# A change to a kernel

A Trainium2 kernel in raw Bass. Each change is traced through the code before it is run; then its result is given, and at the end why.

## The inputs

From the reference program:

~~~python
D_MODEL = 1024
BATCH = 1
SEQ = 512
DEPTH = 2
GRID_W = 64
CTX_LEN = 256
EPS = 1e-6
F32 = jnp.float32
HEAD_DIM = 64
GROUP_W = D_MODEL // 2
D_FF = 256 * ((8 * D_MODEL // 3 + 255) // 256)
N_MOD = 9
NA_HEADS = GROUP_W // HEAD_DIM
NA_WIN_R = 8
NA_WIN_C = 16
NA_QBLK = 16
NA_STRIP = NA_QBLK + NA_WIN_C
SSD_HEADS = GROUP_W // HEAD_DIM
SSD_P = HEAD_DIM
SSD_GROUPS = 2
SSD_STATE = 128
SSD_CONV = 4
SSD_CHUNK = 128
SSD_CONV_CH = GROUP_W + 2 * SSD_GROUPS * SSD_STATE
LRU_W = GROUP_W
LRU_BLOCKS = LRU_W // HEAD_DIM
LRU_BS = LRU_W // LRU_BLOCKS
LRU_CONV = 4
LRU_C = 8.0
DIFF_HEADS = GROUP_W // (2 * HEAD_DIM)
DIFF_QBLK = 128
ROPE_BASE = 10000.0
AB_SPLITS = (GROUP_W, GROUP_W, GROUP_W, GROUP_W, SSD_CONV_CH, 2 * SSD_HEADS)
AB_IN = sum(AB_SPLITS)
CD_SPLITS = (LRU_W, LRU_W, GROUP_W, GROUP_W, GROUP_W)
CD_IN = sum(CD_SPLITS)
kernel_name = 'hybrid_na_ssd_rglru_diffattn_prefix_dit'
~~~

The reference program's inputs, by name, type and shape:

~~~text
x: float32 [1, 512, 1024]
c: float32 [1, 1024]
ctx: float32 [1, 256, 1024]
c_ctx: float32 [1024]
w_mod: float32 [2, 1024, 9216]
b_mod: float32 [2, 9216]
norm_g: float32 [2, 3, 1024]
ffn_w1: float32 [2, 2, 1024, 2816]
ffn_w3: float32 [2, 2, 1024, 2816]
ffn_w2: float32 [2, 2, 2816, 1024]
ab_w_in: float32 [1, 1024, 3088]
ab_w_out: float32 [1, 1024, 1024]
na_q_g: float32 [1, 64]
na_k_g: float32 [1, 64]
na_rpb: float32 [1, 8, 15, 31]
ssd_conv_w: float32 [1, 4, 1024]
ssd_conv_b: float32 [1, 1024]
ssd_dt_bias: float32 [1, 2, 8]
ssd_a_log: float32 [1, 2, 8]
ssd_d: float32 [1, 8]
ssd_norm_g: float32 [1, 512]
cd_w_in: float32 [1, 1024, 2560]
cd_w_out: float32 [1, 1024, 1024]
lru_conv_w: float32 [1, 4, 512]
lru_conv_b: float32 [1, 512]
lru_wa: float32 [1, 2, 8, 64, 64]
lru_ba: float32 [1, 2, 512]
lru_wx: float32 [1, 2, 8, 64, 64]
lru_bx: float32 [1, 2, 512]
lru_lambda: float32 [1, 2, 512]
diff_q_g: float32 [1, 64]
diff_k_g: float32 [1, 64]
diff_lambda: float32 [1, 4, 64]
diff_subln_g: float32 [1, 128]
~~~

## The kernel

This version passes the check below. Parts that the changes do not touch are left out, as marked.

~~~python
from contextlib import ExitStack
import numpy as np
import concourse.bass as bass
import concourse.mybir as mybir
from concourse.alu_op_type import AluOpType as ALU
F32 = mybir.dt.float32
F32R = mybir.dt.float32r
ACT = mybir.ActivationFunctionType
AX = mybir.AxisListType
P = 128
D = 1024
NLAT, NCTX = 512, 256
T = NLAT + NCTX
# ... lines 14 to 20 left out
NT = T // P
TX = T + 16
# ... lines 23 to 60 left out
def build(nc, dr):
    ctx = ExitStack()
    with ctx:
        arena0 = 2048
        def at(name, shape, word, dt=F32):
            return nc.alloc_sbuf_tensor_at(name, shape, dt, offset=arena0 + 4 * word)
# ... lines 67 to 69 left out
        xh, uxh = at("xh", [P, KC, T], w, F32R), at("uxh", [P, KC, TX], w, F32R); w += KC * TX
        XL = w
        xl, uxl = at("xl", [P, KC, T], w, F32R), at("uxl", [P, KC, TX], w, F32R); w += KC * TX
# ... lines 73 to 80 left out
        TB = w
# ... lines 82 to 85 left out
        SQ = w
# ... lines 87 to 91 left out
        M = at("M", [P, 2 * NMT, 2], w); w += 4 * NMT
# ... lines 93 to 96 left out
        eps = at("eps", [P, 1], w); w += 8
# ... lines 98 to 101 left out
        def cst(n):
            return con[:, CCOL[n][0]:CCOL[n][1]]
# ... lines 104 to 120 left out
        pad = [at(f"pad{s}", [P, 774], TB + s * 776) for s in range(2)]
        cb = [at(f"cb{s}", [P, 771], TB + (2 + s) * 776) for s in range(2)]
        sqh, sql = at("sqh", [P, T], TB + 2 * 776, F32R), at("sql", [P, T], TB + 3 * 776, F32R)
        vsa = at("vsa", [P, 6, 512], XH + 4 * TX)
        vsb = at("vsb", [P, 4, 512], XL + 4 * TX)
# ... lines 126 to 128 left out
        nsT += [at(f"nsT{s + 2}", [P, 512], TB + 1792 + s * 512) for s in range(2)]
        rb = at("rb", [P, 8, RPB_RUN], SQ)
        bm = [at(f"bm{s}", [P, 512], TB + s * 512) for s in range(2)]
        namask = at("namask", [P, 3, 256], TB + 1024)
        vst = [at(f"vst{s}", [P, 512], ABX + s * 512) for s in range(2)]
        nst = at("nst", [P, 4, 8], TB + 2816)
# ... lines 135 to 138 left out
        hsa = at("hsa", [P, 6, 512], XH + 4 * TX)
        hsb = at("hsb", [P, 4, 512], XL + 4 * TX)
        hst = [[hsa[:, s, :] for s in range(5)], [hsa[:, 5, :]] + [hsb[:, s, :] for s in range(4)]]
        gy = at("gy", [P, 4, T], VT0)
        SET = (TB, SQ)
# ... lines 144 to 148 left out
        lng, rsg = at("lng", [P, T], TB), at("rsg", [P, T], TB + T)
        vg = [at(f"vg{s}", [P, T], TB + (2 + s) * T) for s in range(2)]
        w = H
        k2 = at("k2", [P, 4, T], w); w += 4 * T
        q2 = at("q2", [P, 4, NLAT], w); w += 4 * NLAT
# ... lines 154 to 158 left out
        hsum, hsuml = at("hsum", [P, 4, NLAT], w), at("hsuml", [P, 4, NLAT], w, F32R)
        xpad = [at(f"xpad{s}", [P, 774], w + s * 776) for s in range(2)] + pad; w += 4 * NLAT
        rope = at("rope", [P, 2, NLAT], w); w += 2 * NLAT
        t2b = at("t2b", [P, NLAT], w); w += NLAT
        assert w <= MR + 3 * D
# ... lines 164 to 174 stand in the diff
            for s_ in shape[1:]:
                n *= s_
            t_ = at(name, shape, fw[0], dt)
            fw[0] += (n + 7) // 8 * 8
            assert fw[0] <= LIMIT, (name, fw[0], LIMIT)
            return t_
        assert FREE <= LIMIT
        wdt, wdh, wdl = small("wdt", [P, P]), small("wdh", [P, P], F32R), small("wdl", [P, P], F32R)
# ... lines 183 to 191 stand in the diff
        par_landed, con_landed, x_landed, out_stored = sem("par_landed"), sem("con_landed"), sem("x_landed"), sem("out_stored")
        raw_landed = [sem("raw_landed0"), sem("raw_landed1")]
        hi_done, lo_done, mm_done = sem("hi_done"), sem("lo_done"), sem("mm_done")
        psum_free = [sem("psum_free0"), sem("psum_free1")]
        h_hi, h_ready = sem("h_hi"), sem("h_ready")
        mini_landed = [sem(f"mini_landed{q}") for q in range(len(MINI_GROUPS))]
        gmini_landed = sem("gmini_landed")
        mini_mm, mini_dot = sem("mini_mm"), sem("mini_dot")
        mod_landed = [sem(f"mod_landed{j}") for j in range(3)]
        mod_dot, mod_prod, mod_sum = sem("mod_dot"), sem("mod_prod"), sem("mod_sum")
        scb0_landed, scb0_ready, scb_landed, scb_ready = (sem("scb0_landed"), sem("scb0_ready"), sem("scb_landed"),
                                                          sem("scb_ready"))
        sc_ready, eps_set, prep_done = sem("sc_ready"), sem("eps_set"), sem("prep_done")
        sq_done, ssq_acc, norm_sum, act_chain, rstd_ready = (sem("sq_done"), sem("ssq_acc"), sem("norm_sum"),
                                                             sem("act_chain"), sem("rstd_ready"))
        u_scaled, u_hi, u_ready, u_read, u_gate = (sem(n) for n in ("u_scaled", "u_hi", "u_ready", "u_read", "u_gate"))
        v_ready, xn_hi, xn_ready, pad_set = sem("v_ready"), sem("xn_hi"), sem("xn_ready"), sem("pad_set")
        fw[0] = FREE
        t1b = [small(f"t1b{s}", [P, NLAT]) for s in range(2)]
        junk = small("junk", [P, P])
        coef = small("coef", [P, 8, 8])
        dl = small("dl", [P, 8])
        dg = small("dg", [P, 4])
        st2 = small("st2", [P, 4, 8])
        hsq, hrs = small("hsq", [P, 3, 16]), small("hrs", [P, 16])
        qg2 = small("qg2", [P, 2])
        fw[0] = FREE
        onq = [at(f"onq{s}", [P, 512], SQ + 2048 + 512 * s) for s in range(2)]
        onq += [small(f"onq{s + 2}", [P, 512]) for s in range(2)]
        wdt_landed, wdt_hi, wdt_lo, dt_mm, dt_copied, dt_turned, dt_abs, dt_exp, dt_set, dve_chain = (
            sem(n) for n in ("wdt_landed", "wdt_hi", "wdt_lo", "dt_mm", "dt_copied", "dt_turned", "dt_abs", "dt_exp", "dt_set", "dve_chain"))
        sql_set, kq_sq, kq_sum, kq_ln, kq_rs, kq_done = (sem(n) for n in ("sql_set", "kq_sq", "kq_sum", "kq_ln", "kq_rs", "kq_done"))
        pad_zero, conv_tap, conv_done, cv_ready = (sem(n) for n in ("pad_zero", "conv_tap", "conv_done", "cv_ready"))
        rb_landed, mask_landed, bm_zero, bm_ready = (sem(n) for n in ("rb_landed", "mask_landed", "bm_zero", "bm_ready"))
        vst_ready = sem("vst_ready")
        vt_done, vs_ready, s_done, nmax_ready, p_ready, pn_ready, tr_done, pt_ready, pv_done, inv_ready = (
            sem(n) for n in ("vt_done", "vs_ready", "s_done", "nmax_ready", "p_ready", "pn_ready", "tr_done", "pt_ready",
                             "pv_done", "inv_ready"))
        cat_hi, na_cat = sem("cat_hi"), sem("na_cat")
        tk_done, tk_ready, acs_mm, tm_set, dend_set, dw_set, xw_ready, st_mm, hm_set, h_set = (
            sem(n) for n in ("tk_done", "tk_ready", "acs_mm", "tm_set", "dend_set", "dw_set", "xw_ready",
                             "st_mm", "hm_set", "h_set"))
        r_mm, d_ready, l_ready, e_ready, m_ready, xdt_ready, y_mm, y_read, gz_done = (
            sem(n) for n in ("r_mm", "d_ready", "l_ready", "e_ready", "m_ready", "xdt_ready", "y_mm", "y_read", "gz_done"))
        cb_set, gsq_done, gn_sum, gn_rs, vg_ready, gcat_hi, ssd_cat = (
            sem(n) for n in ("cb_set", "gsq_done", "gn_sum", "gn_rs", "vg_ready", "gcat_hi", "ssd_cat"))
# ... lines 238 to 248 stand in the diff
        SUM_AT = {(10, 3): 0, (12, 2): 1, (13, 4): 2, (14, 4): 3, (15, 2): 4, (16, 2): 5, (17, 2): 6, (18, 2): 7}
        SWAP_AT = {(13, 5): 0, (14, 5): 1, (15, 6): 2, (16, 4): 3, (17, 1): 4, (18, 0): 5, (19, 0): 6, (19, 6): 7}
        TURN_AT = {(19, 2): 0, (19, 5): 1}
        AB = BASE["ab_in"]
        ABO = BASE["ab_out"]
        NU = 40
        NPR = NU // 2
# ... lines 256 to 276 left out
        def from_banks(buf, a, b):
            banks = buf[:].rearrange("p (h q) -> p h q", h=2)[:, :, 0:T // 2]
            return banks.rearrange("p h (j t) -> p j h t", t=P)[:, a // (2 * P):b // (2 * P)]
        block = ctx.enter_context(nc.Block())
# ... lines 281 to 349 left out
        def _(pe):
# ... lines 351 to 493 left out
            def na_pe():
# ... lines 495 to 508 left out
                def scores(p):
                    if 1 <= p < 17:
                        pe.wait_ge(nmax_ready, 2 * p)
                    if p >= 17:
                        pe.wait_ge(p_ready, 2 * p)
                    heads_ = []
                    for u in (2 * p, 2 * p + 1):
                        h = u % 8
                        hp = slice(64 * (h % 2), 64 * (h % 2) + 64)
                        heads_.append((G[0][:, 512 * (u % 2):512 * (u % 2) + 512], kq[hp, h // 2, :], kq[hp, 4 + h // 2, :]))
                    if p < 16:
                        n = p // 4
                        for bank, kk, qq in heads_:
                            pe.matmul(bank[:, 0:256].rearrange("p (r c) -> p r c", c=32), qq[:, P * n:P * n + P],
                                      strip(kk[:, 0:NLAT], 8, 32, STRIP0[n]), start=True, stop=True)
                        for bank, kk, qq in heads_:
                            pe.matmul(bank[:, 256:512], qq[:, P * n:P * n + P], kk[:, NLAT:T], start=True, stop=True
                                      ).then_inc(s_done, 1)
                    else:
                        for w_ in range(2):
                            for bank, kk, qq in heads_:
                                mm = pe.matmul(bank[:, 256 * w_:256 * w_ + 256], qq[:, NLAT + P * w_:NLAT + P * w_ + P],
                                               kk[:, NLAT:T], start=True, stop=True)
                                if w_ == 1:
                                    mm.then_inc(s_done, 1)
# ... lines 534 to 541 left out
                def values(p):
                    pe.wait_ge(pt_ready, 2 * p + 2)
                    if p >= 2:
                        pe.wait_ge(na_cat, p - 1)
                    for c in range(4):
                        for u in (2 * p, 2 * p + 1):
                            h = u % 8
                            o = NP[64 * (h % 2):64 * (h % 2) + 64, 512 * (p % 2):512 * (p % 2) + 256]
                            if p < 16:
                                g, w_, first, last = (2 * (p // 4) + c if c < 2 else 6 + c), 0, c == 0, c == 3
                            else:
                                g, w_, first, last = 8 + c % 2, c // 2, c % 2 == 0, c % 2 == 1
                            mm = pe.matmul(o[:, P * w_:P * w_ + P], vtile(g)[:, 64 * h:64 * h + 64],
                                           nsT[u % 4][:, P * c:P * c + P], start=first, stop=last)
                    mm.then_inc(pv_done, 1)
# ... lines 557 to 565 left out
            def ssd_pe():
# ... lines 567 to 598 left out
                def prep_y(u):
                    tt, g, st = u // 2, u % 2, u % 2
# ... lines 601 to 618 left out
                def y(u):
                    tt, g, st = u // 2, u % 2, u % 2
# ... lines 621 to 680 left out
            def head_sum(i):
# ... lines 682 to 685 left out
                if i < 4:
                    pe.wait_ge(sql_set, 8 + i + 1)
                    for a, e, _s in SEGS:
                        pe.matmul(NP[:, a:e], blkr[:], sqh[:, a:e], start=True, stop=False)
                        mm = pe.matmul(NP[:, a:e], blkr[:], sql[:, a:e], start=False, stop=True)
                else:
                    pe.wait_ge(kq_sq, 16 + 4 + i + 1)
                    mm = pe.matmul(NP[:, 0:NLAT], cst("blk"), sq[i % 2][:, 0:NLAT], start=True, stop=True)
                mm.then_inc(kq_sum, 1)
            def swap(i):
# ... lines 696 to 700 left out
                src = k2[:, i, 0:NLAT] if i < 4 else q2[:, i - 4, :]
                pe.matmul((B6, B7)[i % 2], cst("swap"), src, start=True, stop=True).then_inc(rope_mm, 1)
            def turn_v(q):
                pe.wait_ge(psum_free[q % 2], (CD + 16 + q) // 2 + 1)
                if q == 0:
                    pe.wait_ge(kq_ln, 16)
                elif q < 3:
                    pe.wait_ge(v2_ready, q)
                else:
                    pe.wait_ge(t2_set, 8)
                for tt in range(NT):
                    mm = pe.transpose((NP, NP, NP, B67)[q][:, P * tt:P * tt + P], vT2[:, q, P * tt:P * tt + P], cst("ident"))
                mm.then_inc(v2_done, 1)
            def cd_in_pe():
                gemm_unnormed(CD, 4, SEGS)
                gemm_staggered(CD + 2, SEGS, 4)
                for c in range(4, CD_IN_T):
                    def under(k):
                        if c in GATES_IN and k in (2, 6):
                            gates(GATES_IN[c], k // 4)
                        if (c, k) in SUM_AT:
                            head_sum(SUM_AT[c, k])
                        if (c, k) in SWAP_AT:
                            swap(SWAP_AT[c, k])
                        if (c, k) in TURN_AT:
# ... lines 726 to 793 stand in the diff
                        if k == KC - 1:
                            mm.then_inc(mm_done, 1)
                for c in range(2, CD_OUT_T):
                    weights_ready(CDO + c, c % 2, (CDO + c) // 2)
# ... lines 798 to 824 left out
        def out_bank(p):
            if p < 16:
                return NP[:, 512 * (p % 2):512 * (p % 2) + P].rearrange("p (r w) -> p r w", w=16)
            return NP[:, 512 * (p % 2):512 * (p % 2) + NCTX]
        @block.scalar
        def _(act):
            chained = [0]
            def chain(ins):
                chained[0] += 1
                ins.then_inc(act_chain, 1)
                act.wait_ge(act_chain, chained[0])
            def split_hi(t, slot, n, nk):
# ... lines 837 to 839 left out
                act.activation(wh[slot][:, 0:nk * P], raw[slot][:, 0:nk * P], ACT.Copy).then_inc(hi_done, 1)
# ... lines 841 to 848 left out
            def sum_mod(it, j, more):
                act.wait_ge(mod_prod, it * 3 + (j + 1))
                act.activation(mraw[:, j, :], mraw[:, j, :], ACT.Copy,
                               accum_out=M[:, bass.ds(it * 3 + (24 + j), 1), 1:2].rearrange("p a s -> p (a s)")
# ... lines 853 to 859 left out
            def up(b, hb, look, mods, ns, unnormed_first):
                def pair(i, nk, late=None, late_more=True, now=None, more=True):
                    split_hi(i * 2 + (b + 2), 0, i + (b // 2 + 1), nk)
                    act.wait_ge(mm_done, i * 2 + (b + 1))
                    if not (isinstance(i, int) and i == 0 and b == 0):
                        act.wait_ge(psum_free[1], i + b // 2)
                    up_out, up_in = (by_block(g1s[:, 0:T]), from_banks(G[0], 0, T)) if ns == T else (g1s[:, 0:ns], G[0][:, 0:ns])
                    act.activation(up_out, up_in, ACT.Silu).then_inc(psum_free[0], 1)
# ... lines 868 to 977 left out
            def ab_in_act():
# ... lines 979 to 987 left out
                def silu_conv(i):
                    act.wait_ge(conv_done, i + 1)
                    for a, e, o in ((0, NLAT, 0), (NLAT, T, 3)):
                        ins = act.activation(cv[:, i, a:e], cb[i % 2][:, a + o:e + o], ACT.Silu,
                                             bias=pr("scb")[:, i:i + 1])
# ... lines 993 to 1034 left out
            def na_act():
# ... lines 1036 to 1038 left out
                def expo(u):
# ... lines 1040 to 1042 left out
                    st = nst[:, u % 4, :]
# ... lines 1044 to 1068 left out
            def ssd_act():
# ... lines 1070 to 1076 left out
                for u in range(12):
                    st = u % 2
# ... lines 1079 to 1097 left out
            def cd_in_act():
# ... lines 1099 to 1106 left out
                def add_bias(i):
                    act.wait_ge(conv_done, 8 + i + 1)
                    for a, e, o in ((0, NLAT, 0), (NLAT, T, 3)):
                        ins = act.activation(xc[:, i, a:e], cb[i % 2][:, a + o:e + o], ACT.Identity,
                                             bias=pr("lcb")[:, i:i + 1])
# ... lines 1112 to 1132 left out
                def gates(p_):
                    for d in range(2):
                        for g, (dst, bias) in enumerate(((lR, "lba"), (lI, "lbx"))):
# ... lines 1136 to 1138 left out
                            act.activation(dst[d][:], (NP, B67)[g][:, 0:T], ACT.Sigmoid,
                                           bias=pr(bias)[:, 4 * d + p_:4 * d + p_ + 1]).then_inc(gate_sig, 1)
                    for d in range(2):
                        e = 4 * d + p_
                        act.wait_ge(gate_sig, 4 * p_ + 2 * d + 1)
                        act.activation(lA[d][:], lR[d][:], ACT.Exp, scale=coef[:, 6, e:e + 1]).then_inc(lru_a, 1)
                        act.wait_ge(lru_a, 2 * p_ + d + 1)
                        act.activation(lR[d][:], lR[d][:], ACT.Tanh, scale=coef[:, 7, e:e + 1]).then_inc(lru_t, 1)
# ... lines 1147 to 1150 left out
                def hi(p_):
                    act.wait_ge(lru_o, p_ + 1)
                    act.activation(gateh[:, p_, :], hsum[:, p_, :], ACT.Copy).then_inc(lru_hi, 1)
                act.wait_ge(xn_ready, 40)
                act.wait_ge(coef_set, 1)
                for c in range(2, CD_IN_T):
# ... lines 1157 to 1171 left out
                    if c == 6:
                        gates(1)
                        hi(0)
                    if c == 7:
                        root(1)
                    if c == 8:
# ... lines 1178 to 1180 left out
                        hi(1)
# ... lines 1182 to 1186 left out
                    if c == 10:
                        gates(3)
                        squares(2)
                        hi(2)
# ... lines 1191 to 1194 left out
                    if c == 12:
# ... lines 1196 to 1198 left out
                        hi(3)
# ... lines 1200 to 1204 left out
                        copy_v(0)
                        copy_v(1)
            def copy_v(q):
                act.wait_ge(v2_done, q + 1)
                act.activation(vtok[:, :, P * q:P * q + P],
# ... lines 1210 to 1246 stand in the diff
            act.activation(sc[:].rearrange("p k s -> p (k s)"), pr("cc"), ACT.Silu).then_inc(sc_ready, 1)
            act.wait_ge(x_landed, 16)
            for j in range(KC):
                square(j, 0, x[:, j, :], T)
            split_hi(0, 0, 0, KC)
# ... lines 1252 to 1270 left out
            down(CDO, KC, KC, 5, NLAT)
# ... lines 1272 to 1274 left out
        def _(dve):
            chained = [0]
            def chain(ins):
                chained[0] += 1
                ins.then_inc(dve_chain, 1)
                dve.wait_ge(dve_chain, chained[0])
            def split_lo(t, slot, nk):
                dve.wait_ge(hi_done, t + 1)
                dve.tensor_tensor(wl[slot][:, 0:nk * P], raw[slot][:, 0:nk * P],
                                  wh[slot][:, 0:nk * P].bitcast(F32), ALU.subtract).then_inc(lo_done, 1)
            def dot(tile, s, scv, out):
                return dve.scalar_tensor_tensor(B67[:], tile, 1.0, scv[:, s, :], ALU.mult, ALU.mult, accum_out=out)
# ... lines 1287 to 1298 left out
            def up(b, hb, look, mods, ns, unnormed_first):
                first = int(unnormed_first)
                def pair(i, nk):
# ... lines 1302 to 1306 left out
                    dve.wait_ge(psum_free[0], i + (b // 2 + 1))
                    if not (isinstance(i, int) and i == 0 and hb == 0):
                        dve.wait_ge(h_ready, i + hb)
                    if ns == T:
                        dve.tensor_tensor(by_block(hf[:, 0:T]), by_block(g1s[:, 0:T]), from_banks(G[1], 0, T), ALU.mult
                                          ).then_inc(psum_free[1], 1)
                    else:
                        dve.tensor_tensor(hf[:, 0:ns], g1s[:, 0:ns], G[1][:, 0:ns], ALU.mult).then_inc(psum_free[1], 1)
# ... lines 1315 to 1333 left out
            def scale_bank(s, n, ns, out):
                dve.wait_ge(mm_done, FIRST_TILE[n] + s + 1)
                dve.tensor_copy(pb[:, s, :], G[s][:, T:T + 2])
                for src, a, b in late_tokens(G[s], ns):
                    ins = dve.tensor_tensor(out[:, a:b], src, rstd[:, a:b], ALU.mult)
# ... lines 1339 to 1345 left out
            def hidden(n, segs):
                dve.wait_ge(psum_free[1], FIRST_TILE[n] // 2 + 1)
                dve.wait_ge(psum_free[0], FIRST_TILE[n] // 2 + 1)
                for a, b, c in segs:
                    ins = dve.scalar_tensor_tensor(hfu[:, a:b], hfu[:, a:b], pb[:, 1, c:c + 1], g1u[:, a:b], ALU.add, ALU.mult)
# ... lines 1351 to 1358 left out
            def down(d, look, same, n, segs, nn=None):
                for i in range(DOWN // 2):
                    for s in range(2):
# ... lines 1362 to 1364 left out
                        for a, b, c in segs:
# ... lines 1366 to 1370 left out
                            elif segs is SEGS:
                                xv = by_block(x[:, j, a:b])[:, 0]
                                ins = dve.scalar_tensor_tensor(xv, from_banks(G[s], a, b)[:, 0], modG[:, n, j, c:c + 1], xv,
                                                               ALU.mult, ALU.add)
                            else:
                                ins = dve.scalar_tensor_tensor(x[:, j, a:b], G[s][:, a:b], modG[:, n, j, c:c + 1],
# ... lines 1377 to 1428 left out
            def norm(n, segs, between):
                ns = segs[-1][1]
                c0 = (n // 3) * NMT + 3 * KC * (n % 3)
                def rest(j):
                    dve.wait_ge(v_ready, 8 * n + j + 1)
                    dve.wait_ge(xn_hi, 8 * n + j + 1)
                    for a, b, c in segs:
                        ins = dve.scalar_tensor_tensor(xl[:, j, a:b], vn[j % 4][:, a:b], M[:, c0 + j, c:c + 1],
                                                       xh[:, j, a:b].bitcast(F32), ALU.add, ALU.subtract)
                    ins.then_inc(xn_ready, 1)
                def scaled(j):
                    if j >= 4:
                        dve.wait_ge(xn_ready, 8 * n + j - 3)
                    for a, b, c in segs:
                        ins = dve.scalar_tensor_tensor(vn[j % 4][:, a:b], x[:, j, a:b], modA[:, n, j, c:c + 1], rstd[:, a:b],
# ... lines 1444 to 1482 left out
            def ab_in_dve():
# ... lines 1484 to 1490 left out
                def conv(i):
# ... lines 1492 to 1496 left out
                    for k in range(4):
# ... lines 1498 to 1500 left out
                        else:
                            ins = dve.scalar_tensor_tensor(dst[:], src[:, k:k + 771], tap, dst[:], ALU.mult, ALU.add)
# ... lines 1503 to 1506 left out
                for c in range(2, AB_IN_T):
# ... lines 1508 to 1534 left out
                    if c == 12:
                        dve.wait_ge(dt_turned, 1)
                        bias = pr("dtb").unsqueeze(1).to_broadcast([P, NT, 16])
# ... lines 1538 to 1549 left out
            def na_dve():
# ... lines 1551 to 1560 left out
                def biased_max(u):
                    dve.wait_ge(s_done, u + 1)
                    st, bank = nst[:, u % 4, :], G[0][:, 512 * (u % 2):512 * (u % 2) + 512]
# ... lines 1564 to 1574 left out
                def normalise(u):
                    st = nst[:, u % 4, :]
# ... lines 1577 to 1584 left out
                def out_lo(p):
                    dve.wait_ge(cat_hi, p + 1)
                    dve.tensor_tensor(cat_view(xl, p), out_bank(p), cat_view(xh, p).bitcast(F32), ALU.subtract
                                      ).then_inc(na_cat, 1)
# ... lines 1589 to 1596 left out
            def ssd_dve():
# ... lines 1598 to 1621 left out
                def decays(u):
                    tt, g, st = u // 2, u % 2, u % 2
# ... lines 1624 to 1635 left out
                def weights(u):
                    tt, g, st = u // 2, u % 2, u % 2
# ... lines 1638 to 1643 left out
                def read_y(tt):
                    dve.wait_ge(y_mm, 2 * tt + 2)
                    for c in range(4):
                        ins = dve.scalar_tensor_tensor(gy[:, c, P * tt:P * tt + P], cv[:, c, P * tt:P * tt + P],
# ... lines 1648 to 1669 left out
            def cd_consts():
                chain(dve.tensor_scalar(coef[:, 5, :], pr("lam"), -1.0, None, ALU.mult))
                dve.tensor_tensor(coef[:, 0, :], coef[:, 5, :], pr("lam"), ALU.max).then_inc(dl_set, 1)
                for q in range(2):
                    dve.scalar_tensor_tensor(t1b[q][:, 0:64], pr("dlam")[:, 128 * q:128 * q + 64], 1.0,
                                             pr("dlam")[:, 128 * q + 64:128 * q + 128], ALU.mult, ALU.mult,
                                             accum_out=dl[:, q:q + 1]).then_inc(dl_set, 1)
# ... lines 1677 to 1689 left out
            def scale_pad(c):
                dve.wait_ge(mm_done, CD + c + 1)
                dve.tensor_copy(pb[:, c, :], G[c][:, T:T + 2])
                for src, a, b in late_tokens(G[c], T):
                    o = 2 if a == 0 else 5
                    ins = dve.tensor_tensor(xpad[c][:, a + o:b + o], src, rstd[:, a:b], ALU.mult)
# ... lines 1696 to 1702 left out
            def cd_in_dve():
# ... lines 1704 to 1718 left out
                def conv(i):
# ... lines 1720 to 1726 left out
                    for k in range(4):
# ... lines 1728 to 1730 left out
                        else:
                            ins = dve.scalar_tensor_tensor(dst[:], src[:, k:k + 771], tap, dst[:], ALU.mult, ALU.add)
# ... lines 1733 to 1755 left out
                def scan(p_):
                    if p_ == 0:
                        dve.wait_ge(conv_done, 8 + 2)
                    for d in range(2):
# ... lines 1760 to 1762 left out
                        if d == 0:
# ... lines 1764 to 1766 left out
                            dve.tensor_tensor_scan(hsum[:, p_, :], A_[:, 0:NLAT], B_[:, 0:NLAT], X_[:, T - 1:T],
                                                   ALU.mult, ALU.add).then_inc(scan_l, 1)
                        else:
                            dve.tensor_tensor_scan(X_[:, T - 1:NLAT - 1:-1], A_[:, T - 1:NLAT - 1:-1],
                                                   B_[:, T - 1:NLAT - 1:-1], 0.0, ALU.mult, ALU.add).then_inc(scan_c, 1)
                            dve.wait_ge(scan_c, e + 1)
                            dve.tensor_tensor_scan(X_[:, NLAT - 1::-1], A_[:, NLAT - 1::-1], B_[:, NLAT - 1::-1],
                                                   X_[:, NLAT:NLAT + 1], ALU.mult, ALU.add).then_inc(scan_l, 1)
                    dve.wait_ge(scan_l, 2 * p_ + 2)
                    dve.tensor_tensor(hsum[:, p_, :], hsum[:, p_, :], lX[1][:, 0:NLAT], ALU.add).then_inc(lru_h, 1)
                def gated(p_):
                    dve.wait_ge(psum_free[p_ % 2], (CD + 4 + p_) // 2 + 1)
# ... lines 1779 to 1792 left out
                for c in range(2, CD_IN_T):
# ... lines 1794 to 1830 left out
                        lo(3)
                    if 13 <= c < 19:
                        kq_norm(c - 11)
                        rotate(c - 13)
# ... lines 1835 to 1885 stand in the diff
                dve.wait_ge(mini_landed[group(j)], 16 * len(MINI_GROUPS[group(j)]))
                for s in range(2):
                    if q + s:
                        dve.wait_ge(mini_dot, 2 * q + s)
# ... lines 1890 to 1896 left out
            for js, src in ((slice(1, 14, 2), pairs), (slice(0, 15, 2), M), (slice(15, 16), M)):
                n_ = len(range(16)[js])
                chain(dve.tensor_tensor(M[:, js, :], src[:, js, :], pr("bmod")[:, js].unsqueeze(2).to_broadcast([P, n_, 2]),
                                        ALU.add))
# ... lines 1901 to 1917 left out
            down(CDO, KC, KC, 4, LSEG, 5)
# ... lines 1919 to 1921 left out
        def _(pool):
            def add_squares(n, ns):
                for j in range(KC - 1):
# ... lines 1925 to 1927 left out
                    else:
                        pool.wait_ge(ssq_acc, 7 * n + j)
                        pool.tensor_tensor(ssq[:, 0:ns], ssq[:, 0:ns], sq[j % 2][:, 0:ns], ALU.add
# ... lines 1931 to 1936 left out
            def ab_pool():
# ... lines 1938 to 1962 left out
                for u in range(12):
                    tt, g, st = u // 2, u % 2, u % 2
# ... lines 1965 to 2015 left out
    def tiles(w_, cols=None):
# ... lines 2017 to 2102 left out
~~~

## The check

Each version is built for the chip and then run in the instruction-level simulator with its race detector on. The run must end, and the outputs must be finite and agree with the reference within bounds. A version can fail by a data race, a semaphore race, a deadlock, NaN or inf, wrong values, a read of memory that it has not written, or a refusal by the build. The simulator fills memory that was never written with NaN and refuses most reads of bytes that still belong to an earlier tile.

## Change 1, to the kernel above

~~~diff
--- before.py
+++ after.py
@@ -164,11 +164,10 @@
         lruw = [at(f"lruw{q}", [P, FH * P - D], MR + 3 * D + q * FH * P + D) for q in range(6)]
         lR, lA, lI, lX = ([at(f"{n}{d}", [P, T], LR + d * 4 * T + q * T) for d in range(2)]
                           for q, n in enumerate(("lR", "lA", "lI", "lX")))
-        ATT = (TB, XL + 4 * TX)
+        ATT = (TB, XL)
         pr2 = [[at(f"pb{q}{s}", [P, T], ATT[q] + s * T) for s in range(2)] for q in range(2)]
         wb = [at(f"wb{q}", [P, T], ATT[q] + 2 * T) for q in range(2)]
         wtb = [at(f"wtb{q}", [P, T], ATT[q] + 3 * T) for q in range(2)]
-        ovb = [at(f"ovb{s}", [P, 512], TB + s * T) for s in range(2)]
         fw = [FREE]
         def small(name, shape, dt=F32):
             n = 1
@@ -183,9 +182,10 @@
         TH = [P, NT, 16]
         dtu, dte, dts, dt2, dtp, dt, dA, ea = (small(n, TH) for n in ("dtu", "dte", "dts", "dt2", "dtp", "dt", "dA", "ea"))
         acs, tm, dend, cdec = (small(n, TH) for n in ("acs", "tm", "dend", "cdec"))
-        G = [ctx.enter_context(nc.psum_tensor(f"G{s}", [P, 1024], F32)) for s in range(2)]
-        NP = ctx.enter_context(nc.psum_tensor("NP", [P, 1024], F32))
-        B67 = ctx.enter_context(nc.psum_tensor("B67", [P, 1024], F32))
+        banks = ctx.enter_context(nc.psum_tensor("banks", [P, 4096], F32))
+        G = [banks[:, 1024 * s:1024 * s + 1024] for s in range(2)]
+        NP, B67 = banks[:, 2048:3072], banks[:, 3072:4096]
+        SC = [banks[:, 1536 * q:1536 * q + 1536] for q in range(2)]
         B6, B7 = B67[:, 0:512], B67[:, 512:1024]
         def sem(name):
             return ctx.enter_context(nc.semaphore(name))
@@ -238,11 +238,11 @@
         names = ("rope_landed lruw_landed coef_exp coef_set dl_set dl_exp dlam_set dg_set v2_done v2_ready rope_mm "
                  "t1_ready t2_set rope_done gate_mm gate_sig lru_a lru_t lru_a2 lru_m lru_ix lru_q lru_b scan_c scan_l "
                  "lru_h lru_o lru_hi cd_cat s2_done max2_ready p2_ready w_done tr2_done wt_ready pv2_done "
-                 "ss_ready rr_ready onr_done on_done oq_done ov_ready oq_hi cd_cat2")
+                 "ss_ready rr_ready onr_done on_done oq_done oq_hi cd_cat2")
         (rope_landed, lruw_landed, coef_exp, coef_set, dl_set, dl_exp, dlam_set, dg_set, v2_done, v2_ready, rope_mm,
          t1_ready, t2_set, rope_done, gate_mm, gate_sig, lru_a, lru_t, lru_a2, lru_m, lru_ix, lru_q, lru_b, scan_c, scan_l,
          lru_h, lru_o, lru_hi, cd_cat, s2_done, max2_ready, p2_ready, w_done, tr2_done, wt_ready, pv2_done,
-         ss_ready, rr_ready, onr_done, on_done, oq_done, ov_ready, oq_hi, cd_cat2) = (sem(n) for n in names.split())
+         ss_ready, rr_ready, onr_done, on_done, oq_done, oq_hi, cd_cat2) = (sem(n) for n in names.split())
         CD, CDO = BASE["cd_in"], BASE["cd_out"]
         NA2 = 16
         GATES_IN = {4: 0, 7: 1, 9: 2, 11: 3}
@@ -726,68 +726,74 @@
                             turn_v(TURN_AT[c, k])
                     gemm(CD + c, c % 2, (CD + c) // 2, KC, xh, xl, LSEG if 4 <= c < 8 or 12 <= c < 16 else HALVES, under)
             def cd_mid_pe():
-                def scores(a):
+                def scores(a, part):
                     qt, h = a // 4, a % 4
-                    for s in range(2):
-                        if a == 0:
-                            pe.wait_ge(psum_free[s], CDO // 2)
-                        else:
-                            pe.wait_ge(p2_ready, 2 * a + s - 1)
-                    if a < 4:
-                        pe.wait_ge(rope_done, 5 + a)
-                    for b_ in range(0, T, 256):
-                        for s in range(2):
-                            hp = slice(64 * s, 64 * s + 64)
-                            mm = pe.matmul(G[s][:, b_:b_ + 256], q2[hp, h, P * qt:P * qt + P], k2[hp, h, b_:b_ + 256],
-                                           start=True, stop=True)
-                            if b_ == 512:
-                                mm.then_inc(s2_done, 1)
+                    if part == 0:
+                        if a < 2:
+                            for s in range(2):
+                                pe.wait_ge(psum_free[s], CDO // 2)
+                        if a == 1:
+                            pe.wait_ge(v2_ready, 3)
+                        if a >= 2:
+                            pe.wait_ge(p2_ready, 2 * a - 2)
+                        if a < 4:
+                            pe.wait_ge(rope_done, 5 + a)
+                    for s, b_ in ((0, 0), (1, 256), (0, 512), (1, 512), (0, 256), (1, 0))[3 * part:3 * part + 3]:
+                        hp = slice(64 * s, 64 * s + 64)
+                        mm = pe.matmul(SC[a % 2][:, T * s + b_:T * s + b_ + 256], q2[hp, h, P * qt:P * qt + P],
+                                       k2[hp, h, b_:b_ + 256], start=True, stop=True)
+                    if part:
+                        mm.then_inc(s2_done, 1)
                 def turn(a):
                     pe.wait_ge(w_done, a + 1)
                     if a:
-                        pe.wait_ge(wt_ready, a)
+                        pe.wait_ge(on_done, a)
                     else:
-                        pe.wait_ge(v2_ready, 3)
+                        pe.wait_ge(v2_ready, 4)
                     for k in range(NT):
-                        mm = pe.transpose(NP[:, P * k:P * k + P], wb[a % 2][:, P * k:P * k + P], cst("ident"))
+                        mm = pe.transpose(B67[:, P * k:P * k + P], wb[a % 2][:, P * k:P * k + P], cst("ident"))
                     mm.then_inc(tr2_done, 1)
                 def values(a):
                     pe.wait_ge(wt_ready, a + 1)
-                    if a >= 2:
-                        pe.wait_ge(on_done, a - 1)
-                    else:
-                        pe.wait_ge(v2_ready, 4)
                     h = a % 4
                     for k in range(NT):
-                        mm = pe.matmul((B6, B7)[a % 2][:, 0:P], wtb[a % 2][:, P * k:P * k + P],
+                        mm = pe.matmul(B67[:, T:T + P], wtb[a % 2][:, P * k:P * k + P],
                                        vtok[:, k, P * h:P * h + P], start=(k == 0), stop=(k == NT - 1))
                     mm.then_inc(pv2_done, 1)
                 for a in range(NA2 + 3):
                     if a < NA2:
-                        scores(a)
+                        scores(a, 0)
+                    if 3 <= a:
+                        values(a - 3)
+                    if a < NA2:
+                        scores(a, 1)
                     if a == 0:
                         turn_v(2)
                         turn_v(3)
                     if 2 <= a <= NA2 + 1:
                         turn(a - 2)
-                    if 3 <= a:
-                        values(a - 3)
-                for qt in range(4):
-                    pe.wait_ge(onr_done, qt + 1)
-                    if qt >= 2:
-                        pe.wait_ge(ov_ready, qt - 1)
-                    for h in range(4):
-                        mm = pe.transpose((B6, B7)[qt % 2][:, P * h:P * h + P], onq[qt][:, P * h:P * h + P], cst("ident"))
-                    mm.then_inc(oq_done, 1)
+                    if a == NA2 + 1:
+                        turn_o(0)
+            def turn_o(qt):
+                pe.wait_ge(onr_done, qt + 1)
+                if qt >= 2:
+                    pe.wait_ge(cd_cat2, qt - 1)
+                for h in range(4):
+                    mm = pe.transpose(NP[:, 512 * (qt % 2) + P * h:512 * (qt % 2) + P * h + P], onq[qt][:, P * h:P * h + P],
+                                      cst("ident"))
+                mm.then_inc(oq_done, 1)
             def cd_out_pe():
                 def step(s, k):
                     return gemm_step(s, k, KC, gateh if k < 4 else xh, hsuml if k < 4 else xl, LSEG)
                 for s in range(2):
                     weights_ready(CDO + s, s, CDO // 2)
+                turn_o(1)
+                turn_o(2)
                 for k in range(KC):
                     if k == 0:
                         pe.wait_ge(cd_cat, 4)
                     if k == 4:
+                        turn_o(3)
                         pe.wait_ge(cd_cat2, 4)
                     for s in range(2):
                         mm = step(s, k)
@@ -1210,37 +1216,50 @@
                                (NP, NP, NP, B67)[q][:, 0:T].rearrange("p (t e) -> p t e", e=P), ACT.Copy).then_inc(v2_ready, 1)
             def cd_mid_act():
                 def att(a):
-                    if a < NA2:
-                        for s in range(2):
-                            act.wait_ge(max2_ready, 2 * a + s + 1)
-                            if a >= 2:
-                                act.wait_ge(w_done, a - 1)
-                            act.activation(pr2[a % 2][s][:], G[s][:, 0:T], ACT.Exp, bias=st2[:, a % 4, s:s + 1],
-                                           accum_out=st2[:, a % 4, 2 + s:3 + s]).then_inc(p2_ready, 1)
                     if 2 <= a <= NA2 + 1:
                         act.wait_ge(tr2_done, a - 1)
                         if a >= 4:
                             act.wait_ge(pv2_done, a - 3)
-                        act.activation(wtb[a % 2][:], NP[:, 0:T], ACT.Copy).then_inc(wt_ready, 1)
+                        act.activation(wtb[a % 2][:], B67[:, 0:T], ACT.Copy).then_inc(wt_ready, 1)
+                    if a < NA2:
+                        act.wait_ge(max2_ready, a + 1)
+                        if a >= 2:
+                            act.wait_ge(w_done, a - 1)
+                        for s in range(2):
+                            act.activation(pr2[a % 2][s][:], SC[a % 2][:, T * s:T * s + T], ACT.Exp, bias=st2[:, a % 4, s:s + 1],
+                                           accum_out=st2[:, a % 4, 2 + s:3 + s]).then_inc(p2_ready, 1)
                     if a >= 4:
-                        b = a - 4
-                        act.wait_ge(on_done, b + 1)
-                        if b:
-                            act.wait_ge(ss_ready, b)
-                        act.activation(junk[:], onq[b // 4][:, P * (b % 4):P * (b % 4) + P], ACT.Square,
-                                       accum_out=hsq[:, 0, b:b + 1]).then_inc(ss_ready, 1)
+                        head_squares(a - 4)
+                def head_squares(b):
+                    act.wait_ge(on_done, b + 1)
+                    if b:
+                        act.wait_ge(ss_ready, b)
+                    act.activation(junk[:], onq[b // 4][:, P * (b % 4):P * (b % 4) + P], ACT.Square,
+                                   accum_out=hsq[:, 0, b:b + 1]).then_inc(ss_ready, 1)
+                def head_norm(a, b):
+                    act.wait_ge(ss_ready, b)
+                    chain(act.activation(hsq[:, 1, a:b], hsq[:, 0, a:b], ACT.Ln, bias=eps[:, 0:1], scale=1.0 / P))
+                    act.activation(hrs[:, a:b], hsq[:, 1, a:b], ACT.Exp, scale=-0.5).then_inc(rr_ready, 1)
+                def hi(qt):
+                    act.wait_ge(oq_done, qt + 1)
+                    act.activation(xh[:, 4:8, P * qt:P * qt + P],
+                                   NP[:, 512 * (qt % 2):512 * (qt % 2) + 512].rearrange("p (h t) -> p h t", h=4), ACT.Copy,
+                                   scale=dg[:, 0:1]).then_inc(oq_hi, 1)
                 copy_v(2)
-                for a in range(NA2 + 4):
+                for a in range(NA2):
                     att(a)
                     if a == 0:
                         copy_v(3)
-                act.wait_ge(ss_ready, NA2)
-                chain(act.activation(hsq[:, 1, :], hsq[:, 0, :], ACT.Ln, bias=eps[:, 0:1], scale=1.0 / P))
-                act.activation(hrs[:], hsq[:, 1, :], ACT.Exp, scale=-0.5).then_inc(rr_ready, 1)
-                for qt in range(4):
-                    act.wait_ge(ov_ready, qt + 1)
-                    act.activation(xh[:, 4:8, P * qt:P * qt + P], ovb[qt % 2][:].rearrange("p (h t) -> p h t", h=4), ACT.Copy
-                                   ).then_inc(oq_hi, 1)
+                head_norm(0, 12)
+                att(NA2)
+                att(NA2 + 1)
+                hi(0)
+                head_squares(NA2 - 2)
+                hi(1)
+                head_squares(NA2 - 1)
+                head_norm(12, 16)
+                hi(2)
+                hi(3)
             act.wait_ge(scb0_landed, 16)
             act.activation(scb0[:], scb0[:], ACT.Silu).then_inc(scb0_ready, 1)
             act.wait_ge(par_landed, 16)
@@ -1835,51 +1854,57 @@
                     if c >= 18:
                         rotate(c - 12)
             def cd_mid_dve():
-                def att(a):
-                    if a >= 4:
-                        b = a - 4
-                        dve.wait_ge(pv2_done, b + 1)
-                        dve.tensor_scalar(onq[b // 4][:, P * (b % 4):P * (b % 4) + P], (B6, B7)[b % 2][:, 0:P],
-                                          st2[:, b % 4, 4:5], None, ALU.mult).then_inc(on_done, 1)
-                    if a < NA2:
-                        for s in range(2):
-                            dve.wait_ge(s2_done, 2 * a + s + 1)
-                            dve.tensor_reduce(st2[:, a % 4, s:s + 1], G[s][:, 0:T], AX.X, ALU.max, negate=True
-                                              ).then_inc(max2_ready, 1)
-                    if 1 <= a <= NA2:
-                        b = a - 1
-                        st = st2[:, b % 4, :]
-                        dve.wait_ge(p2_ready, 2 * b + 2)
-                        if b >= 4:
-                            dve.wait_ge(on_done, b - 3)
-                        dve.reciprocal(st[:, 4:6], st[:, 2:4]).then_inc(inv_ready, 1)
-                        dve.wait_ge(inv_ready, NU + 2 * b + 1)
-                        dve.scalar_tensor_tensor(st[:, 6:7], st[:, 5:6], dl[:, 5:6], st[:, 2:3], ALU.mult, ALU.mult
-                                                 ).then_inc(inv_ready, 1)
-                        dve.wait_ge(inv_ready, NU + 2 * b + 2)
-                        if b >= 2:
-                            dve.wait_ge(tr2_done, b - 1)
-                        dve.scalar_tensor_tensor(wb[b % 2][:], pr2[b % 2][1][:], st[:, 6:7], pr2[b % 2][0][:], ALU.mult, ALU.add
-                                                 ).then_inc(w_done, 1)
-                dve.wait_ge(dlam_set, 1)
-                for a in range(NA2 + 4):
-                    att(a)
-                dve.wait_ge(dg_set, 1)
-                dve.wait_ge(rr_ready, 1)
-                for qt in range(4):
+                def weigh(b):
+                    st = st2[:, b % 4, :]
+                    dve.wait_ge(p2_ready, 2 * b + 2)
+                    if b >= 4:
+                        dve.wait_ge(on_done, b - 3)
+                    dve.reciprocal(st[:, 4:6], st[:, 2:4]).then_inc(inv_ready, 1)
+                    dve.wait_ge(inv_ready, NU + 2 * b + 1)
+                    dve.scalar_tensor_tensor(st[:, 6:7], st[:, 5:6], dl[:, 5:6], st[:, 2:3], ALU.mult, ALU.mult
+                                             ).then_inc(inv_ready, 1)
+                    dve.wait_ge(inv_ready, NU + 2 * b + 2)
+                    if b >= 2:
+                        dve.wait_ge(tr2_done, b - 1)
+                    dve.scalar_tensor_tensor(wb[b % 2][:], pr2[b % 2][1][:], st[:, 6:7], pr2[b % 2][0][:], ALU.mult, ALU.add
+                                             ).then_inc(w_done, 1)
+                def out(b):
+                    dve.wait_ge(pv2_done, b + 1)
+                    dve.tensor_scalar(onq[b // 4][:, P * (b % 4):P * (b % 4) + P], B67[:, T:T + P],
+                                      st2[:, b % 4, 4:5], None, ALU.mult).then_inc(on_done, 1)
+                def biggest(a):
+                    dve.wait_ge(s2_done, a + 1)
+                    dve.tensor_reduce(st2[:, a % 4, 0:2], SC[a % 2].rearrange("p (s t) -> p s t", s=2), AX.X, ALU.max,
+                                      negate=True).then_inc(max2_ready, 1)
+                def normed(qt):
+                    dve.wait_ge(rr_ready, 1 if qt < 3 else 2)
                     ap = onq[qt][:].rearrange("p (h d) -> p h d", h=4)
                     dve.tensor_tensor(ap, ap, heads(hrs[:, 4 * qt:4 * qt + 4], 4, P), ALU.mult).then_inc(onr_done, 1)
-                for qt in range(5):
-                    if qt < 4:
-                        dve.wait_ge(oq_done, qt + 1)
-                        if qt >= 2:
-                            dve.wait_ge(cd_cat2, qt - 1)
-                        dve.tensor_scalar(ovb[qt % 2][:], (B6, B7)[qt % 2], dg[:, 0:1], None, ALU.mult).then_inc(ov_ready, 1)
-                    if qt:
-                        q = qt - 1
-                        dve.wait_ge(oq_hi, qt)
-                        dve.tensor_tensor(xl[:, 4:8, P * q:P * q + P], ovb[q % 2][:].rearrange("p (h t) -> p h t", h=4),
-                                          xh[:, 4:8, P * q:P * q + P].bitcast(F32), ALU.subtract).then_inc(cd_cat2, 1)
+                def out_lo(qt):
+                    dve.wait_ge(oq_hi, qt + 1)
+                    dve.scalar_tensor_tensor(xl[:, 4:8, P * qt:P * qt + P],
+                                             NP[:, 512 * (qt % 2):512 * (qt % 2) + 512].rearrange("p (h t) -> p h t", h=4),
+                                             dg[:, 0:1], xh[:, 4:8, P * qt:P * qt + P].bitcast(F32), ALU.mult, ALU.subtract
+                                             ).then_inc(cd_cat2, 1)
+                dve.wait_ge(dlam_set, 1)
+                dve.wait_ge(dg_set, 1)
+                for a in range(NA2 + 2):
+                    if 1 <= a <= NA2:
+                        weigh(a - 1)
+                    if a >= 3:
+                        out(a - 3)
+                    if a < NA2:
+                        biggest(a)
+                    if a == NA2:
+                        normed(0)
+                normed(1)
+                normed(2)
+                out(NA2 - 1)
+                out_lo(0)
+                out_lo(1)
+                normed(3)
+                out_lo(2)
+                out_lo(3)
             dve.memset(eps[:], EPS).then_inc(eps_set, 1)
             dve.wait_ge(scb0_ready, 1)
             for q, j in enumerate(DVE_MINI):
~~~

### Trace

1. Hunks in order.
- ATT[1] moves from XL+4*TX to XL; `ovb` goes.
- PSUM becomes one `banks` [P,4096]. G[0] is banks 0-1, G[1] 2-3, NP 4-5, B67 6-7. SC[0] is banks 0-2 and SC[1] banks 3-5.
- `ov_ready` goes.
- PE: scores in two parts into SC; turn and values in B67; `turn_o` moved, partly into cd_out.
- ACT: wtb copy before exp, split head_norm, `hi` reading NP.
- DVE: weigh, out, biggest, normed, out_lo.

2. PSUM size. Old: 4 tensors × 1024 words; new: 4096 words × 4 = 16384 bytes, the same 16 KiB. Slices are access patterns, and the kernel already reslices such patterns (`bank[:, 0:256].rearrange`).

3. Does any score cross a bank? In SC, columns are 768s + b_, so the starts are 0, 256, 512, 768, 1024, 1280, each 256 wide. None crosses a multiple of 512. The bases 0 and 1536 are bank aligned. Every matmul is start and stop together, so clearing bits in a shared bank harms nothing.

4. Do two row tiles collide? s=0 is rows 0-63, s=1 rows 64-127. The order is (s0, bank 0), (s1, bank 2), (s0, bank 1), (s1, bank 2), (s0, bank 0), (s1, bank 1). Only bank 1 is shared, by the third and sixth. The Trainium skill's PSUM page says different row tiles may not write one bank at once. The fifth is on the same row tile as the third and starts before the sixth; matmuls start and complete in program order, so the third's stream is over by then. Neighbours never share a bank. This looks deliberate, with a small residual doubt.

5. Is SC free at first? scores(0) and scores(1) wait `psum_free[s]` ≥ CDO//2. scores(1) covers NP, which turn_v(2) writes and copy_v(2) reads; `pe.wait_ge(v2_ready, 3)` closes that. turn_v(2) is in PE trip 0 and copy_v(2) precedes att(0), so no cycle. At a≥2, `p2_ready` ≥ 2a-2 is exactly the two exps of each of 0..a-2; those exps follow biggest by max2_ready. At a=7: 12 = 2×6, right.

6. Counts. s2_done now rises once per a, on the sixth matmul; biggest waits a+1. The reduce reads [P,2,768] and writes [P,2], matching st2 columns 0:2. max2_ready rises once; exp waits a+1. SC[0] and SC[1] share no bank, so biggest(a+1) and exp(a) do not collide.

7. B67: transposes fill 0:768 (bank 6 and half of 7), values 768:896 in bank 7. Can PE write bank 7 during a read? turn(a) waits on_done a, so out(a-1) has read. The previous wtb copy was waited by values(a-1) through wt_ready. values(a) waits wt_ready a+1, so the copy of a is over. out(a) waits pv2_done a+1, and the next turn waits for out. turn(0) waits v2_ready 4, which covers copy_v(3) and vtok for values(0). The six accumulating matmuls are adjacent on PE, with no transpose between them.

8. Steady cycle, trip 8. PE: part 0 of scores(8) (p2_ready 14), values(5) (wt_ready 6, from att(7)), part 1, turn(6) (w_done 7, on_done 6). DVE: weigh(7) (p2_ready 16 from att(7), tr2_done 6 = turn(5)), out(5), biggest(8). on_done 6 is out(5), fed by values(5) earlier in the same PE trip. ACT: copy 6 (tr2_done 7, pv2_done 5), then exp(8) (max2_ready 9, w_done 7). Nothing waits on itself.

9. st2 reuse: exp(a) writes columns 2:4 after w_done a-1, and weigh(a-4) was the last reader. weigh(b) rewrites column 4 after on_done b-3, which is out(b-4). Closed.

10. ATT[1] at XL spans XL to XL+4*768 = xl[:,0:4]. Who else reads it? cd_in gemms read xl; exp(1) is behind s2_done 2, after all of them on PE. Data live into mid (k2, q2, vT2, gateh, hsum) is produced while those gemms still read xl, and copy_v(0) and copy_v(1) feed vtok from transposes issued inside tile 19; a working layout cannot have them in xl. cd_out takes k<4 from `gateh`/`hsuml`. out_lo writes xl[:,4:8], from XL+3072, exactly where wtb[1] ends. Disjoint.

11. Tail. DVE trip 16: weigh(15), out(13), normed(0); trip 17: out(14). ACT: head_norm(0,12) follows att(15), whose last square is 11; ss_ready ≥ 12 holds, and rr_ready becomes 1 before att(16). normed(0) therefore cannot block turn(15), which wants on_done 15. turn_o(0) in PE trip 17 waits onr_done 1; DVE had already waited p2_ready 32, so exp(15)'s reads of NP are over. values(15) waits wt_ready 16 from att(17), which precedes hi(0) on ACT.

12. Then DVE runs normed(1), normed(2), out(15), out_lo(0). PE turn_o(1) wants onr_done 2; turn_o(2) wants onr_done 3 and cd_cat2 1. ACT: hi(0), square 14 (on_done 15), hi(1) (oq_done 2), square 15 (on_done 16), head_norm(12,16), giving rr_ready 2. DVE out_lo(1) wants oq_hi 2, normed(3) rr_ready 2, out_lo(2) oq_hi 3. turn_o(3) wants onr_done 4 and cd_cat2 2, both before out_lo(2). hi(3) then out_lo(3) give cd_cat2 4. No cycle.

13. New dependency: hi(1) on ACT needs turn_o(1), which sits after `weights_ready(CDO + s, ...)`. If ACT or DVE split those two tiles only after mid, this would hang. The cd_in split lines are left out. The printed `up` splits tile i*2+b+2 before waiting for tile i*2+b, a look-ahead of two, and cd_out's first two tiles fit that scheme. No printed line shows a hang.

14. turn_o(3) sits between k=3 and k=4 of the open G groups (banks 0 and 2) and writes bank 5, so the zero region differs. Bank 4 is rewritten by turn_o(2) after out_lo(0), bank 5 by turn_o(3) after out_lo(1); each out_lo waits oq_hi, so ACT and DVE do not read a bank together.

15. Operands. hi scales NP by `dg[:,0:1]`, a [P,1] pointer that ACTIVATE accepts. ACT has no direct dg_set wait, but DVE waits it before normed(0), which leads through onr_done and oq_done to hi. out_lo has one PSUM tensor input and shapes [P,4,128]; both engines form NP·dg, so hi plus lo is the value. onq is rescaled only after its squares, through rr_ready. Legal and ordered.

16. Forecast: no fault is certain or shown. The riskiest access is turn_o's write of NP over SC[1], closed by `pe.wait_ge(onr_done, qt + 1)` behind p2_ready 32. Remaining doubts are the unseen cd_in weight splits and the row-tile sharing of bank 1. The version is expected to pass.

Verdict before the run: it passes the check (chance of passing: 83 in 100).

### Result

The version failed with a data race.

~~~text
PsumBankConflict: PSUM bank conflict (core 0): PE WRITE(banks) and the earlier PE WRITE(banks) both use PSUM bank 1, partitions 0-31, and nothing orders them: the earlier instruction is PE instruction #12836 and engine PE is only synchronized with PE instructions through #12833. PSUM collision: two Tensor Engine matmuls from different row tiles (stationary operands at SBUF partitions 0 and 64, tiling mode 64x128) write the same PSUM bank quadrant (partitions 0-127 and 0-127) without ordering. The PE array runs different row tiles of one tiling mode concurrently; on trn2 this is NRT error 1004 (PSUM_COLLISION) at 4 or more fp32 columns per matmul and silently wrong sums at 1-2 columns.
Prior Instruction I-6900 :  PE Matmult out=[dt.float32@banks_set+512:[[4096, 128], [1, 256]]] in=[dt.float32@k2_160_set+512:[[3072, 64], [1, 256]], dt.float32@q2_161_set:[[2048, 64], [1, 128]]] start_tensor_calc=True stop_tensor_calc=True tile_size=(64, 128) tile_position=(0, 0) 
Current Instruction I-6903 :  PE Matmult out=[dt.float32@banks_set+768:[[4096, 128], [1, 256]]] in=[dt.float32@k2_160_set+196608:[[3072, 64], [1, 256]], dt.float32@q2_161_set+131072:[[2048, 64], [1, 128]]] start_tensor_calc=True stop_tensor_calc=True tile_size=(64, 128) tile_position=(64, 0)  update:S[s2_done]++1
~~~

## Trying a fix

Step 4 names the pair but wrongly lets program order settle it. Both writes belong to `scores(0)`. I-6900 is the third matmul, `(0, 512)`: column 512, row tile 0. I-6903 is the sixth, `(1, 0)`: column 768 * 1 + 0 = 768, row tile 64. Both lie in bank 1, columns 512 to 1023. PE is synchronized only through #12833, before #12836. The packed `SC` sets it off: six 256-column pieces fill three banks, so two row tiles must share the middle bank; the old `G[s]` kept them apart. A repair that keeps this packing and this order has to make the sixth matmul wait for the third's completion. Reordering alone supplies no wait. The third ends part 0, so `s2_done` can count both parts, and `biggest` must count two per `a`. The same wait mends every `a` and `SC[1]`, whose shared bank is 4.

~~~diff
--- before.py
+++ after.py
@@ -741,8 +741,9 @@
                     for s, b_ in ((0, 0), (1, 256), (0, 512), (1, 512), (0, 256), (1, 0))[3 * part:3 * part + 3]:
                         hp = slice(64 * s, 64 * s + 64)
+                        if (s, b_) == (1, 0):
+                            pe.wait_ge(s2_done, 2 * a + 1)
                         mm = pe.matmul(SC[a % 2][:, T * s + b_:T * s + b_ + 256], q2[hp, h, P * qt:P * qt + P],
                                        k2[hp, h, b_:b_ + 256], start=True, stop=True)
-                    if part:
-                        mm.then_inc(s2_done, 1)
+                    mm.then_inc(s2_done, 1)
                 def turn(a):
                     pe.wait_ge(w_done, a + 1)
@@ -1874,5 +1875,5 @@
                                       st2[:, b % 4, 4:5], None, ALU.mult).then_inc(on_done, 1)
                 def biggest(a):
-                    dve.wait_ge(s2_done, a + 1)
+                    dve.wait_ge(s2_done, 2 * a + 2)
                     dve.tensor_reduce(st2[:, a % 4, 0:2], SC[a % 2].rearrange("p (s t) -> p s t", s=2), AX.X, ALU.max,
                                       negate=True).then_inc(max2_ready, 1)
~~~

The third matmul raises `s2_done` to 2a+1 and the sixth waits for it, so bank 1 or 4 changes row tile only after completion. The sixth raises it to 2a+2, which `biggest` awaits. The awaited matmul is already issued, so no cycle arises. Increments stay on PE in order, as in the passing kernel. The main risk is a left-out use of `s2_done` or a later fault in the rewritten tail. Chance of passing: 83 in 100.

The patched version passed the check.

The pass confirms that the wait on `s2_done` closes the reported conflict, and that the doubled counts agree with `biggest`; the patched version was not run on a chip. It cures the fault: the awaited increment is on the third matmul itself. It gives up the overlap of the sixth with the third, and keeps the packed `SC`. The pass covers the two hunks together, and neither was tested alone. The wait is a repair that keeps this packing and this order of the matmuls; a layout that gives each row tile its own banks, as the old `G[s]` did, would also remove the pair.

## Why change 1 failed

The deciding rule is in both the message and the Trainium skill's PSUM page, titled "PSUM — Partial Sum Buffer": different row tiles may not access one bank at the same time, and software must synchronise them. Before the change, `G[0]` for s=0 and `G[1]` for s=1 gave each row tile its own banks. The rule holds on a chip, but whether this exact spacing collides there was not measured.

The trace in hindsight. Step 4 found the exact pair, "the third and sixth", and cited the right rule. It then closed the suspicion with "matmuls start and complete in program order, so the third's stream is over by then". In-order completion means only that the third does not end after the sixth. It does not mean that it ends before the sixth starts, and the Trainium skill's TensorE page says that matmuls on different row groups run concurrently, with starts about 4 ns apart. The fifth matmul was treated as a barrier, but it carries no semaphore. "This looks deliberate" stood in for evidence. Step 16 repeated the error by listing the sharing as a mere doubt. The first run stopped at this conflict, so the counts and slots in the other steps got support from a run only when the patched version passed.

To carry over. When a PSUM relayout packs matmuls whose stationary operands start at different partitions into one bank, list bank, 32-partition quadrant and row tile for each matmul. Every cross-tile pair of one tiling mode that shares a bank and a quadrant must be ordered by a wait on the earlier matmul's completion, directly or through a chain of waits over other engines, or by an explicit drain. Issue order or an intervening matmul is not such a wait.
